# A change to a kernel

A Trainium2 kernel in raw Bass. Each change is traced through the code before it is run; then its result is given, and at the end why.

## The inputs

From the reference program:

~~~python
D_MODEL = 2048
BATCH = 1
SEQ = 256
DEPTH = 1
HEAD_DIM = 128
DIL_GROUPS = ((128, 1), (512, 4), (2048, 16))
HEADS_PER_DIL_GROUP = 4
N_HEADS_A = HEADS_PER_DIL_GROUP * len(DIL_GROUPS)
N_HEADS_B = 4
WIDTH_A = N_HEADS_A * HEAD_DIM
WIDTH_B = N_HEADS_B * HEAD_DIM
A_OUT = HEADS_PER_DIL_GROUP * HEAD_DIM
D_IN = 3 * WIDTH_A + 3 * WIDTH_B + 2 * D_MODEL
D_FF = 5632
CONV_WIDTH = 3
PLE_DIM = 256
BLOCK = 128
RMS_EPS = 1e-6
ALIBI_MAX = 8.0
N_Q_HEADS = 16
N_KV_HEADS = 2
HEAD_DIM_2 = 64
Q_PER_KV = N_Q_HEADS // N_KV_HEADS
WINDOW = 128
ATTN_WIDTH = N_Q_HEADS * HEAD_DIM_2
KV_WIDTH = N_KV_HEADS * HEAD_DIM_2
SSM_GROUP = 16
SSM_GROUPS = 32
SSM_WIDTH = SSM_GROUP * SSM_GROUPS
SSM_STATE = 64
DT_MIN = 0.001
DT_MAX = 0.1
IN_COLS = ATTN_WIDTH + 2 * KV_WIDTH + SSM_WIDTH + 2 * D_MODEL
NEG_BIG = -1e30
_drawn_inputs = setup_inputs
def setup_inputs(seed=0):
    out = dict(first_inputs(seed))
    for name, value in second_inputs(seed + 1).items():
        if name != "x":
            out[name + "_2"] = value
    return out
def setup_inputs(seed=0):
    import zlib
    import numpy as np
    out = dict(_drawn_inputs(seed))
    spreads = {}
    factors = {'conv_b': 6.741,
     'attn_norm_g_2': 8.0,
     'b_in_2': 8.0,
     'attn_sinks_2': 8.0,
     'ssm_a_re_2': 64.0,
     'ssm_a_im_2': 64.0,
     'ssm_log_dt_2': 64.0,
     'ssm_b_re_2': 64.0,
     'ssm_b_im_2': 64.0,
     'ssm_c_re_2': 64.0,
     'ssm_c_im_2': 64.0,
     'b_glu_2': 8.0,
     'ffn_norm_g_2': 5.733,
     'conv_b_2': 8.0,
     'final_norm_g_2': 7.775}
    for name, (base, spread) in spreads.items():
        noise = np.random.default_rng([zlib.crc32(name.encode()), seed]).standard_normal(out[name].shape)
        drawn = base * np.exp(spread * noise) if base else spread * noise
        out[name] = __import__('jax').numpy.asarray(drawn.astype(out[name].dtype))
    for name, factor in factors.items():
        out[name] = (out[name] * factor).astype(out[name].dtype)
    return out
~~~

## The kernel

This version passes the check below. Parts that the changes do not touch are left out, as marked.

~~~python
import math
from contextlib import ExitStack
import numpy as np
import concourse.bass as bass
from concourse import mybir
F32 = mybir.dt.float32
F32R = mybir.dt.float32r
I32 = mybir.dt.int32
ALU = mybir.AluOpType
ACT = mybir.ActivationFunctionType
AX = mybir.AxisListType
P = 128
TOK = 256
D = 2048
DT = D // P
FF = 5632
FT = FF // P
# ... lines 18 to 25 left out
QA, KA, VA, QB, KB, VB, GATE_A, GATE_B = 0, 12, 24, 36, 40, 44, 48, 64
# ... lines 27 to 61 left out
class Stage:
    def __init__(self, name, slots, bodies, x, x_ready, evac):
        self.name, self.slots, self.bodies = name, slots, bodies
        self.x, self.x_ready, self.evac = x, x_ready, evac
        self.crossed, self.spare, self.late, self.hi_first = (), None, {}, None
        self.written_out, self.left_first = 1, 0
        self.banks, self.lag = None, 1
        self.pieces = [-(-kt // PIECE_KT) for _, _, kt, _ in slots]
        self.ppb = sum(self.pieces)
        assert self.ppb % RING == 0
    def walk(self, first):
        crossed = self.crossed if first else ()
        return list(crossed) + [(s, j) for s, n in enumerate(self.pieces) for j in range(n) if (s, j) not in crossed]
    def through(self, i, s):
        if isinstance(i, int) and i == 0:
            return max(n for n, (at, _) in enumerate(self.walk(True)) if at == s) + 1
        return i * self.ppb + sum(self.pieces[:s + 1])
def place(stages):
    piece = group = 0
    done = {"act": 0, "dve": 0}
    owner, before, last = [], [], {}
    for st in stages:
        st.piece0, st.group0, st.evac0 = piece, group, done[st.evac]
# ... lines 85 to 94 left out
    for st in stages:
        st.owner, st.before = owner, before
    return piece, group
def build(nc, a, out):
    with ExitStack() as ctx:
        def sb(name, shape, dt=F32, scope=ctx):
            return scope.enter_context(nc.sbuf_tensor(name, shape, dt))
        def sem(name):
            return ctx.enter_context(nc.semaphore(name))
        hT = sb("hT", [P, DT, TOK])
        with ExitStack() as scope:
            m2T = sb("m2T", [P, DT, TOK], scope=scope)
        act_hi = sb("act_hi", [P, DT, TOK], F32R)
# ... lines 108 to 121 left out
        pT = sb("pT", [P, 2, TOK])
        rstd = sb("rstd", [P, TOK])
        small_c = sb("small_c", [P, 2])
        half_b = sb("half_b", [P, PROJ2 - GATE_AT])
        sinks = sb("sinks", [P, HEADS_2])
        ssm, ssm_i = sb("ssm", [P, 30, STATE_TILES]), sb("ssm_i", [P, STATE_TILES], I32)
# ... lines 128 to 134 stand in the diff
        def param(name, j):
            return par[:, PAR[name][0] + j:PAR[name][0] + j + 1]
        def param_at(name, j):
            return par[:, bass.ds(PAR[name][0] + j, 1)]
        ident, ones, tri = table("ident"), table("ones"), table("tri")
        ONES_AT = TAB["ones"][0]
        def over(kept, *buffers):
# ... lines 142 to 147 left out
        T = TOK
# ... lines 149 to 153 left out
        mT, eT, tmp, sg, sq_x = over(
# ... lines 155 to 157 left out
        pooled = lambda n: n - (n > 2)
# ... lines 159 to 163 left out
        p_hi, p_lo = over(2 * FT * T, ("p_hi", [P, 2, T], F32R), ("p_lo", [P, 2, T], F32R))
# ... lines 165 to 171 left out
        vtok = tab[:, 2 * BLK:2 * BLK + T].rearrange("p (k c) -> p k c", k=2)
        turn_t = tab[:, 2 * BLK + T:2 * BLK + 3 * T].rearrange("p (k t) -> p k t", k=2)
        x2_hi, x2_lo, glu_v, glu_g = over(
            PROJ2 * T, ("x2_hi", [P, 16, T], F32R), ("x2_lo", [P, 16, T], F32R), ("glu_v", [P, 4, T]), ("glu_g", [P, 4, T]))
# ... lines 176 to 181 stand in the diff
        ps_o = ctx.enter_context(nc.psum_tensor("ps_o", [P, 512], F32))
        ps_n = ctx.enter_context(nc.psum_tensor("ps_n", [P, 512], F32))
        x_landed = [sem(f"x_landed{i}") for i in range(4)]
        par_landed, tab_landed, p_landed = sem("par_landed"), sem("tab_landed"), sem("p_landed")
# ... lines 186 to 189 left out
        piece_used = sem("piece_used")
        evacuated = {"act": sem("evac_act"), "dve": sem("evac_dve")}
        x_hi_ready = sem("x_hi_ready")
        split_ready = sem("split_ready")
        f_ready = sem("f_ready")
        consts, halved = sem("consts"), sem("halved")
        gained = sem("gained")
        resid_ready = sem("resid_ready")
# ... lines 198 to 203 stand in the diff
        gates_open = sem("gates_open")
        gated, gated_hi = sem("gated"), sem("gated_hi")
        biased_ready = sem("biased_ready")
# ... lines 207 to 228 left out
        def cols(w, kt, x0, step, at=0):
            return (a[w], lambda i: i * (step // G * P) + at // G * P, kt, x0)
        def main_x(first):
            return lambda j: (split_ready, first + j + 1)
        act_x, f_x, p_x = (act_hi, act_lo), (f_hi, f_lo), (p_hi, p_lo)
# ... lines 234 to 240 stand in the diff
        sum_split = at
        STORES = ((0, 1), (1, 1), (2, 2), (4, 4), (8, 4), (12, 2), (14, 1), (15, 1))
        tiles = lambda w, ts: [cols(w, 16, 0, 0, t * P) for t in ts]
        branch1 = [s for k in range(2) for s in
                   (cols("w_branch_a", 4, 0, 2 * G, k * G), cols("w_branch_b", 4, 4, 2 * G, k * G))]
        branch2 = [s for k in range(4) for s in
                   (cols("w_branch_attn_2", 8, 0, 4 * G, k * G), cols("w_branch_ssm_2", 4, 12, 4 * G, k * G))]
        pair = lambda w: [cols(w, 16, 0, 2 * G), cols(w, 16, 0, 2 * G, G)]
        quad = lambda w, kt: [cols(w, kt, 0, 4 * G, k * G) for k in range(4)]
        st_in = Stage("in", pair("w_in"), QB // 4, act_x, main_x(SPLIT["mix"]), "dve")
        st_mix = Stage("mix", tiles("w_in", range(QB, QB + 36, 2)), 1, act_x, None, "dve")
        st_rest = Stage("rest", [cols("w_in", 16, 0, 2 * G, (QB + 36) * P), cols("w_in", 16, 0, 2 * G, (QB + 38) * P)],
                        2, act_x, None, "dve")
        st_branch = Stage("branch", branch1, 4, (y_hi, y_lo), lambda j: (split_ready, SPLIT["y1"] + 2), "dve")
        st_out = Stage("out", pair("w_out"), 4, act_x, main_x(SPLIT["merged"]), "act")
        st_up = Stage("up", [cols("w_up", 16, 0, 2 * G, at) for at in (0, FF, G, FF + G)], 11, act_x,
# ... lines 257 to 263 stand in the diff
        st_glu = Stage("glu", [cols("w_glu_2", 4, 8, 0, k * G) for k in range(4)], 1, (x2_hi, x2_lo),
                       lambda j: (split_ready, SPLIT["ssm_y"] + 1), "act")
        st_in2c = Stage("in2c", tiles("w_in_2", ORDER_2[21:]), 1, act_x, None, "dve")
        st_branch2 = Stage("branch2", branch2, 2, (x2_hi, x2_lo), lambda j: (split_ready, SPLIT["ssm"] + 1), "dve")
        st_out2 = Stage("out2", pair("w_out_2"), 4, act_x, main_x(SPLIT["merged2"]), "dve")
# ... lines 269 to 275 stand in the diff
        st_in.crossed, st_in.spare, st_in.written_out, st_in.hi_first = ACROSS, ps_a, 2, 0
        st_in.late = {13: [(0, 0)], 14: [(0, 1)], 15: [(1, 0)]}
        st_up.crossed, st_up.spare, st_up.hi_first = ACROSS, ps_a, 8
# ... lines 279 to 285 stand in the diff
        place(stages)
        def bodies(eng, st, body):
            end = st.bodies - st.left_first
            for i in range(st.written_out):
# ... lines 290 to 295 left out
        def bank_of(st, i, s):
            if st.spare and isinstance(i, int) and i == 0 and s < 2:
                return st.spare[s]
            if st.banks is not None:
                kind, n = st.banks[s % len(st.banks)]
                return (bank if kind == "bank" else ps_t)[n]
            return bank[(st.group0 + s) % 2]
        def with_epilogue(eng, st, piece, epilogue, beside=None, carried=None, carry_at=None, ahead=0, late=None):
# ... lines 304 to 331 left out
        def _(sp):
            sp.dma_start(par[:, 0:DT], a["params"][:, 0:DT]).then_inc(first_landed, 16)
            for st in stages:
                def states(n):
# ... lines 336 to 351 left out
                    for m in which(at_rot, STATE_TILES, n):
                        if m >= ROT_RING:
                            sp.wait_ge(x_ready, m - ROT_RING + 1)
                            sp.wait_ge(x_im_ready, m - ROT_RING + 1)
                        sp.wait_ge(rot_kept[m % 2], 16 * (m // 2 + 1))
                        sp.dma_start(rot[:, m % ROT_RING, :, :].rearrange("p i t -> p (i t)"), rot_dram[m, :, :]
                                     ).then_inc(rot_landed[m % ROT_RING], 16)
                    for m in which(at_stack, STATE_TILES, n):
                        if m < 2:
                            continue
                        sp.wait_ge(u_split, m // 8 + 1)
                        if m >= STATE_RING:
                            sp.wait_ge(v_ready, m - STATE_RING + 1)
                        stack_u(sp, m)
                def matrices(n):
                    for c in which(lambda c: at_chunk(c) - 3, 4, n):
                        sp.wait_ge(piece_used, st_down.piece0)
                        if c:
                            sp.wait_ge(b_split, c)
                        sp.dma_start(b_raw[0:96, :, :], a["bc_pad"][0:96, 4 * c:4 * c + 4, 0:TOK]).then_inc(b_raw_landed, 16)
                    if n == 20:
                        sp.dma_start(c_raw[:, :, :], a["bc_pad"][:, :, TOK:]).then_inc(c_raw_landed, 16)
                def body(i, first, st=st):
                    at_row = [col(i) if isinstance(i, int) else sp.snap(col(i)) for _, col, _, _ in st.slots]
                    for at, (s, j) in enumerate(st.walk(first)):
# ... lines 377 to 380 left out
                        if not (first and st.piece0 + at < RING):
                            sp.wait_ge(lo_ready, q - RING + 1)
                            sp.sem_inc(slots_freed, 1)
# ... lines 384 to 390 left out
                        if st is st_in and first and 1 <= at < 4:
                            if at == 1:
                                sp.wait_ge(x_landed[0], 16)
                            sp.dma_start(hT[:, 4 * at:4 * at + 4, :], a["xT"][:, 4 * at:4 * at + 4, :]
                                         ).then_inc(x_landed[at], 16)
                        if st is st_in and first and at == 4:
                            sp.dma_start(ones, a["tables"][:, ONES_AT:]).then_inc(ones_landed, 16)
                        if st is st_in and isinstance(i, int) and i == 1 and at == 2:
# ... lines 399 to 404 stand in the diff
            for n, (t, k) in enumerate(STORES):
                if n % 2 == 0:
                    sp.wait_ge(split_ready, at + n + 1)
                    sp.dma_start(out[:, t:t + k, :], hT[:, t:t + k, :]).then_inc(stored, 16)
            sp.wait_ge(stored, 16 * len(STORES))
        @block.tensor
        def _(pe):
            def mm(o, l, r, start, stop):
                return pe.matmul(o, l, r, start=start, stop=stop, skip_group_check=True)
            def stream(st, beside=None, inside=None):
                xh, xl = st.x
                def body(i, first):
                    for at, (s, j) in enumerate(st.walk(first)):
                        _, _, kt, x0 = st.slots[s]
                        ps = bank_of(st, i, s)
                        if j == 0 and isinstance(i, int):
                            before = st.before[st.group0 + i * len(st.slots) + s]
                            if before is not None:
                                eng, n = st.owner[before]
                                pe.wait_ge(evacuated[eng], n)
                        elif j == 0:
                            behind = 2 if st.banks is None else len(st.banks)
                            pe.wait_ge(evacuated[st.evac], st.evac0 + i * len(st.slots) + s + 1 - behind)
# ... lines 428 to 430 left out
                        if first and s == 0 and st.hi_first is not None:
# ... lines 432 to 435 left out
                            for t in range(n):
                                if t % 2 == 0:
                                    pe.wait_ge(x_hi_ready, st.hi_first + 2 * j + t // 2 + 1)
# ... lines 439 to 465 left out
                        if apart and j == st.pieces[s] - 1:
                            pe.wait_ge(lo_ready, q + 1)
                            for c in range(2):
# ... lines 469 to 476 left out
                                last.then_inc(piece_used if c else left_ready, 1)
# ... lines 478 to 493 left out
                        last.then_inc(piece_used, 1)
# ... lines 495 to 499 left out
            def sum_squares(n):
                if n == 0:
                    pe.wait_ge(ones_landed, 16)
                if n == 2:
                    pe.wait_ge(quarters_added, 1)
                    mm(ps_n[:, 0:TOK], ones, eT[:, 0, :], True, False)
                    mm(ps_n[:, 0:TOK], ones, eT[:, 1, :], False, True).then_inc(sum_ready, 1)
                    return
                if n in COLUMNS:
                    for k in range(3):
# ... lines 510 to 516 stand in the diff
                        for t in range(2):
                            last = mm(ps_n[:, t:t + 1], sq[:, t * P:(t + 1) * P], ones[:, 0:1], k == 0 and t == 0, k == 2)
                    last.then_inc(sum_ready, 1)
                    return
                pe.wait_ge(sq_used, 8 * pooled(n) + 7)
                mm(ps_n[:, 0:TOK], ones, sq_sum(n)[:, 0, :], True, False)
                pe.wait_ge(sq_ready, 8 * pooled(n) + 8)
                mm(ps_n[:, 0:TOK], ones, sq_slot(n, 1)[:, 0, :], False, False)
                mm(ps_n[:, 0:TOK], ones, sq_slot(n, 1)[:, 1, :], False, True).then_inc(sum_ready, 1)
            def spread_columns(n):
                pe.wait_ge(factors_ready, COLUMNS.index(n) + 1)
                for t in range(2):
                    last = mm(ps_n[:, TOK + t * P:TOK + (t + 1) * P], col[:, t:t + 1].to_broadcast([P, P]), ident, t == 0, t == 1)
                last.then_inc(spread, 1)
            def idle(n):
                for _ in range(n):
                    mm(ps_o[:, 0:TOK], ones, table("distw")[:, 0:TOK], True, True)
# ... lines 534 to 543 left out
            def mixer_1(n):
                if n == 4:
                    pe.wait_ge(evacuated["dve"], st_mix.evac0)
# ... lines 547 to 657 left out
            for _ in range(12):
                mm(ps_n[:, 0:TOK], rstd[:, 0:P], rstd[:, :], True, True)
            stream(st_in, sums_beside(0))
            pe.wait_ge(tab_landed, 16)
            stream(st_mix, None, mixer_1)
# ... lines 663 to 675 stand in the diff
            stream(st_glu)
            stream(st_in2c)
            stream(st_branch2)
            stream(st_out2)
# ... lines 680 to 685 left out
        def _(act):
            def hi(st):
                def piece(i, j, s):
# ... lines 689 to 691 left out
                    act.wait_ge(raw_landed[k], 16 * (st.piece0 // RING + j // RING + 1) + i * (16 * st.ppb // RING))
                    if not (isinstance(i, int) and q < RING):
                        act.wait_ge(piece_used, q - RING + 1)
                    act.activation(w_hi[:, k, 0:n, :], w_raw[:, k, 0:n, :], ACT.Copy).then_inc(hi_ready, 1)
                return piece
            def ahead(st, pieces):
                for at in pieces:
                    hi(st)(0, at, st.walk(True)[at][0])
            def stream(st, epilogue=None, beside=None, carried=None, carry_at=None, ahead=0, late=None):
                return with_epilogue(act, st, hi(st), epilogue, beside, carried, carry_at, ahead, late)
            def whole(st, i, s):
                act.wait_ge(piece_used, st.piece0 + st.through(i, s))
            def square(n, j, k, src):
# ... lines 705 to 714 stand in the diff
                    act.activation(dst[:, bass.ds(2 * pair, 2), :], ps, ACT.Copy).then_inc(evacuated["act"], 1)
                return ep
            def square_residual(st, n, done, done0):
                def ep(i, s):
                    pair = i * len(st.slots) + s
                    act.wait_ge(done, done0 + pair + 1)
                    square(n, pair, s % 2, hT[:, bass.ds(2 * pair, 2), :])
                return ep
            def root(n):
                act.wait_ge(sum_ready, n + 1)
                if n in COLUMNS:
                    act.activation(col, ps_n[:, 0:2], ACT.Sqrt, bias=eps[:, 0:1], scale=1.0 / D).then_inc(std_ready, 1)
                    return
                act.activation(rstd[:, :], ps_n[:, 0:TOK], ACT.Sqrt, bias=eps[:, 0:1],
                               scale=1.0 / D).then_inc(std_ready, 1)
# ... lines 730 to 736 stand in the diff
                if n == 0 and c == 0:
                    act.wait_ge(first_landed, 16)
# ... lines 739 to 745 stand in the diff
                for t in range(4 * c, 4 * c + 4):
                    if n == 2 and t == 4 * c + 2:
                        act.wait_ge(resid_ready, 2 * c + 2)
# ... lines 749 to 754 stand in the diff
                        round_up(n, piece)
                    if n == 0 and 4 <= piece < 11:
                        for j in ((0, 1) if piece == 4 else (piece - 3,)):
                            square(n, j, j % 2, hT[:, 2 * j:2 * j + 2, :])
# ... lines 759 to 761 left out
            def open_gates(st):
                def ep(i, s):
# ... lines 764 to 766 left out
                    act.wait_ge(evacuated["dve"], st_mix.evac0 + n + 1)
# ... lines 768 to 770 left out
            def round_gated(st):
                def ep(i, s):
                    if s % 2 == 1 or isinstance(i, int) and i == 0 and s == 0:
                        return
                    pair = i * 2 + s // 2 - 1
                    act.wait_ge(gated, pair + 1)
                    act.activation(act_hi[:, bass.ds(2 * pair, 2), :], proj1[:, bass.ds(GATE_A + 2 * pair, 2), :],
                                   ACT.Copy, scale=0.5).then_inc(gated_hi, 1)
                return ep
            def add_bias(st):
                def ep(i, s):
                    tile = ORDER_2[{st_in2: 0, st_in2b: 20, st_in2c: 21}[st] + s]
                    gate = tile >= GATE_AT
                    act.wait_ge(evacuated["dve"], st.evac0 + s + 1)
# ... lines 785 to 831 left out
            def mixer_2(n, last_ple):
# ... lines 833 to 841 left out
                if n in (10, 30):
                    pair = n // 30
# ... lines 844 to 861 left out
                for h in which(lambda h: at_head(h) + LEAD + 6, HEADS_2, n):
                    act.wait_ge(p_turned, 8 + h + 1)
                    act.activation(pT2_buf, ps_t[1][:, 0:BLK], ACT.Copy).then_inc(pt_kept, 1)
                for h in which(lambda h: at_head(h) + LEAD + 3, HEADS_2, n):
# ... lines 866 to 868 left out
                    act.activation(b[:, P:BLK], b[:, P:BLK], ACT.Copy, scale=small2[:, o + 11:o + 12]).then_inc(p_norm, 1)
                for h in which(lambda h: at_head(h) + LEAD + 8, HEADS_2, n):
                    if h % 2:
                        act.wait_ge(o_ready, 8 + h // 2 + 1)
                        act.activation(proj2[:, Q2 + h // 2, :], ps_n[:, 0:TOK], ACT.Copy).then_inc(o_kept, 1)
            def gelu_gate(st, base, func):
                def ep(i, s):
# ... lines 876 to 878 left out
                    act.wait_ge(evacuated["dve"], st.evac0 + 2 * i + 1)
# ... lines 880 to 883 left out
            act.dma_start(hT[:, 0:4, :], a["xT"][:, 0:4, :]).then_inc(x_landed[0], 16)
# ... lines 885 to 889 left out
            last = stream(st_rest, open_gates(st_rest), None, last)
            stream(st_branch, round_gated(st_branch), None, last)
            def last_gated(piece):
                if piece == 1:
# ... lines 894 to 900 stand in the diff
            act.wait_ge(sq_used, 8 * pooled(1) + 6)
            act.activation(sq_slot(1, 1)[:, 0, :], ps[:, 0:TOK], ACT.Square).then_inc(left_squared, 1)
            whole(st_out, end, 1)
# ... lines 904 to 916 stand in the diff
                        act.activation(eT[:, x, :], hT[:, x, :], ACT.Square).then_inc(quarter_squared, 1)
                if piece == 13:
                    root(2)
            last = stream(st_up, gelu_gate(st_up, 0, ACT.Gelu_apprx_tanh), beside_up, ahead=4)
            def scan_tables(n):
                for c in which(at_chunk, 4, n):
# ... lines 923 to 925 left out
                    act.activation(b_new[0:96, :, :], b_raw[0:96, :, :], ACT.Copy).then_inc(b_rounded, 1)
# ... lines 927 to 932 left out
                for m in which(at_store, STATE_TILES, n):
                    act.wait_ge(rot_ready, m + 1)
                    act.activation(rot_new[:, m % 2, NEG_SIN, :], rot_new[:, m % 2, SIN, :], ACT.Copy,
                                   scale=-1.0).then_inc(negated, 1)
                    act.wait_ge(negated, m + 1)
                    act.dma_start(rot_dram[m, :, :], rot_new[:, m % 2, :, :].rearrange("p i t -> p (i t)")
# ... lines 939 to 955 stand in the diff
                if not (isinstance(i, int) and n == 0):
                    act.wait_ge(ple_used, n)
                act.activation(sg[:, :, :], bank_of(st_gate, i, s)[:, :].rearrange("p (c t) -> p c t", c=2),
                               ACT.Sigmoid).then_inc(evacuated["act"], 1)
# ... lines 960 to 972 left out
            def glu(i, s):
                whole(st_glu, i, s)
                dst, func = (glu_v, ACT.Identity) if s < 2 else (glu_g, ACT.Sigmoid)
# ... lines 976 to 979 left out
                last.then_inc(evacuated["act"], 1)
# ... lines 981 to 986 left out
            def square_and_weigh(i, s):
                square_6(i, s)
                act.drain()
                pair = i * len(st_down2.slots) + s
# ... lines 991 to 996 left out
            act.wait_ge(sq_used, 8 * pooled(6) + 6)
            act.wait_ge(left_added, 1)
            act.activation(sq_slot(6, 1)[:, 0, :], hT[:, 14, :], ACT.Square).then_inc(left_squared, 1)
            act.wait_ge(evacuated["dve"], st_down2.evac0 + 8)
            act.activation(sq_slot(6, 1)[:, 1, :], hT[:, 15, :], ACT.Square).then_inc(sq_ready, 1)
# ... lines 1002 to 1006 left out
            for n, (t, k) in enumerate(STORES):
                if n % 2:
                    act.wait_ge(split_ready, sum_split + n + 1)
                    act.dma_start(out[:, t:t + k, :], hT[:, t:t + k, :]).then_inc(stored, 16)
        @block.vector
        def _(dve):
# ... lines 1013 to 1021 left out
            def ahead(st, pieces):
                for at in pieces:
                    lo(st)(0, at, st.walk(True)[at][0])
            def stream(st, epilogue=None, beside=None, carried=None, carry_at=None, ahead=0):
                return with_epilogue(dve, st, lo(st), epilogue, beside, carried, carry_at, ahead)
            def whole(st, i, s):
                dve.wait_ge(piece_used, st.piece0 + st.through(i, s))
            def split(src, hi, lo):
# ... lines 1030 to 1040 stand in the diff
            over_tokens = rstd[:, :].unsqueeze(1).to_broadcast([P, 2, TOK])
            def round_off(n, c):
                rounded = {0: 0, 2: 8, 3: 16, 4: 24, 5: 32}[n] + 2 * c
                gain = {0: "g_mix_pre", 2: "g_ffn_pre", 3: None, 4: "attn_norm_g_2", 5: "ffn_norm_g_2"}[n]
                if gain is None:
                    x = slice(4 * c, 4 * c + 4)
                    dve.wait_ge(x_hi_ready, rounded + 2)
                    dve.tensor_tensor(act_lo[:, x, :], hT[:, x, :], act_hi[:, x, :].bitcast(F32),
                                      ALU.subtract).then_inc(split_ready, 1)
                    return
                for t in range(4 * c, 4 * c + 4):
                    if t % 2 == 0:
                        dve.wait_ge(x_hi_ready, rounded + t % 4 // 2 + 1)
                    last = dve.scalar_tensor_tensor(out=act_lo[:, t, :], in0=hT[:, t, :], scalar=param(gain, t),
                                                    in1=act_hi[:, t, :].bitcast(F32), op0=ALU.mult, op1=ALU.subtract)
                last.then_inc(split_ready, 1)
            def round_off_beside(n, ahead=None):
                def beside(piece):
                    if piece < 3:
                        if ahead and piece < 2:
                            ahead(piece + 2)
                        round_off(n, piece + 1)
                    if piece == 7 and n != 3:
# ... lines 1064 to 1071 stand in the diff
                    dve.tensor_tensor(t, src[:, x, :], over, ALU.mult)
                    dve.drain()
                    dve.tensor_tensor(hT[:, x, :], hT[:, x, :], t, ALU.add).then_inc(resid_ready, k // 2)
            def scaled_to(st, dst, pair0=0):
                def ep(i, s):
                    whole(st, i, s)
                    t = (pair0 + i * len(st.slots) + s) * 2
                    dve.tensor_tensor(dst[:, bass.ds(t, 2), :],
                                      bank_of(st, i, s)[:, :].rearrange("p (c t) -> p c t", c=2),
                                      over_tokens, ALU.mult).then_inc(evacuated["dve"], 1)
# ... lines 1082 to 1250 left out
            def mixer_2(n):
# ... lines 1252 to 1258 left out
                if n in (9, 30):
                    pair = n // 30
# ... lines 1261 to 1363 left out
            def gated_sum_1(i, s):
# ... lines 1365 to 1368 left out
                pair = i * 2 + s // 2
# ... lines 1370 to 1397 left out
            def scaled_pairs(st, at):
                def ep(i, s):
                    whole(st, i, s)
                    t = ORDER_2[at + s]
                    dve.tensor_tensor(proj2[:, t:t + 2, :], bank_of(st, i, s)[:, :].rearrange("p (c t) -> p c t", c=2),
                                      over_tokens, ALU.mult).then_inc(evacuated["dve"], 1)
                return ep
            def ffn(st, base, w, b, tiles, value_conv):
                def ep(i, s):
# ... lines 1407 to 1409 left out
                    pair = ps[:, :].rearrange("p (c t) -> p c t", c=2)
# ... lines 1411 to 1413 left out
                    if s == 0:
                        conv(gate_y, ps, w, b, 2 * i, tiles).then_inc(evacuated["dve"], 1)
                        return
                    if value_conv:
                        conv(val_y, ps, w, b, 2 * i + FT, tiles).then_inc(evacuated["dve"], 1)
# ... lines 1419 to 1421 left out
                    else:
                        dve.tensor_tensor(val_y[:, :, :], pair, over_tokens, ALU.mult).then_inc(evacuated["dve"], 1)
# ... lines 1424 to 1427 left out
                    split(val_y[:, :, :], f_hi[:, bass.ds(2 * i, 2), :], f_lo[:, bass.ds(2 * i, 2), :]).then_inc(f_ready, 1)
                return ep
            def add_to_residual(st):
                def ep(i, s):
                    whole(st, i, s)
                    h = hT[:, bass.ds((i * len(st.slots) + s) * 2, 2), :]
                    dve.tensor_tensor(h, h, bank_of(st, i, s)[:, :].rearrange("p (c t) -> p c t", c=2),
                                      ALU.add).then_inc(evacuated["dve"], 1)
# ... lines 1436 to 1441 stand in the diff
                dve.drain()
                dve.tensor_tensor(h, h, sg[:, :, :], ALU.add).then_inc(ple_used, 1)
            dve.memset(rstd[:, :], 0.0).then_inc(zeros, 1)
# ... lines 1445 to 1458 left out
            at_b = PAR["b_in_2"][0] + GATE_AT
            dve.tensor_scalar(half_b[:, :], par[:, at_b:at_b + PROJ2 - GATE_AT], 0.5, None, ALU.mult).then_inc(halved, 1)
            last = stream(st_mix, scaled_to(st_mix, proj1, QB // 2), mixer_1, last)
# ... lines 1462 to 1477 stand in the diff
                    round_off(2, 2)
                if piece == 5:
                    normed(mT, 0, 3)
# ... lines 1481 to 1488 left out
                if piece == 9:
                    dve.tensor_tensor(eT[:, 0:4, :], eT[:, 0:4, :], eT[:, 8:12, :], ALU.add)
                    dve.drain()
                    dve.tensor_tensor(eT[:, 0:2, :], eT[:, 0:2, :], eT[:, 2:4, :], ALU.add).then_inc(quarters_added, 1)
# ... lines 1493 to 1495 left out
            def beside_down(n):
                if n == 8:
                    dve.wait_ge(p_landed, 16)
                    dve.drain()
                    split(pT[:, :, :], p_hi[:, :, :], p_lo[:, :, :]).then_inc(split_ready, 1)
# ... lines 1501 to 1507 left out
                    output_matrices(n - 31)
                if n in (39, 42):
                    turn_tables((n - 39) // 3)
# ... lines 1511 to 1525 stand in the diff
                    fed(1)
                if piece == 1:
                    round_off(3, 1)
# ... lines 1529 to 1540 left out
            split(proj2[:, U2:U2 + 4, :], x2_hi[:, 8:12, :], x2_lo[:, 8:12, :]).then_inc(split_ready, 1)
            def beside_glu(piece):
                if piece in (1, 3):
# ... lines 1544 to 1546 left out
                    split(proj2[:, Q2 + 4 * c:Q2 + 4 * c + 4, :], x2_hi[:, 4 * c:4 * c + 4, :],
                          x2_lo[:, 4 * c:4 * c + 4, :]).then_inc(split_ready, 1)
            stream(st_glu, None, beside_glu, last)
            def gate_glu(piece):
                if piece == 2:
                    dve.wait_ge(evacuated["act"], st_glu.evac0 + 4)
                    dve.tensor_tensor(glu_v[:, :, :], glu_v[:, :, :], glu_g[:, :, :], ALU.mult)
                    dve.drain()
                    split(glu_v[:, :, :], x2_hi[:, 12:16, :], x2_lo[:, 12:16, :]).then_inc(split_ready, 1)
# ... lines 1556 to 1580 left out
        def _(pool):
            def add_squares(n, then=None):
                for j in range(7):
# ... lines 1584 to 1586 left out
                    else:
                        pool.wait_ge(sq_used, 8 * pooled(n) + j)
# ... lines 1589 to 1624 left out
            def add_gained(n, src, gain, st, beside=None):
                def scale(j):
                    pool.wait_ge(evacuated["act"], st.evac0 + j + 1)
                    for t in (2 * j, 2 * j + 1):
                        last = pool.tensor_scalar(src[:, t, :], src[:, t, :], param(gain, t), None, ALU.mult)
                    last.then_inc(gained, 1)
                    if beside:
# ... lines 1632 to 1643 stand in the diff
            for n in (5, 6):
                add_squares(n)
def tables():
    t = np.zeros((P, TAB_COLS), np.float32)
# ... lines 1648 to 1651 left out
        at, n = TAB[name]
# ... lines 1653 to 1666 left out
        at, n = PAR[name]
# ... lines 1668 to 1710 left out
~~~

## The check

Each version is built for the chip and then run in the instruction-level simulator with its race detector on. The run must end, and the outputs must be finite and agree with the reference within bounds. A version can fail by a data race, a semaphore race, a deadlock, NaN or inf, wrong values, a read of memory that it has not written, or a refusal by the build. The simulator fills memory that was never written with NaN and refuses most reads of bytes that still belong to an earlier tile.

## Change 1, to the kernel above

~~~diff
--- before.py
+++ after.py
@@ -128,7 +128,7 @@
         col = sb("col", [P, 8])[:, 0:2]
         half_bias = lambda j: half_b[:, j:j + 1]
         eps, one = small_c[:, 0:1], small_c[:, 1:2]
-        COLUMNS = (1, 6)
+        COLUMNS, APART = (1, 3, 6), (1, 6)
         def table(name):
             at, n = TAB[name]
             return tab[:, at:at + n]
@@ -176,6 +176,7 @@
         rot_dram = nc.dram_tensor("rot_kept", (STATE_TILES, P, 3 * TOK), F32, kind="Internal").ap()
         b_dram = nc.dram_tensor("b_kept", (STATE_TILES, 96, TOK), F32, kind="Internal").ap()
         c_dram = nc.dram_tensor("c_kept", (P, STATE_TILES * 64), F32, kind="Internal").ap()
+        e_dram = nc.dram_tensor("e_kept", (P, 8 * TOK), F32, kind="Internal").ap()
         bank = [ctx.enter_context(nc.psum_tensor(f"bank{i}", [P, 512], F32)) for i in range(2)]
         ps_a = [ctx.enter_context(nc.psum_tensor(f"ps_a{i}", [P, 512], F32)) for i in range(2)]
         ps_t = [ctx.enter_context(nc.psum_tensor(f"ps_t{i}", [P, 512], F32)) for i in range(2)]
@@ -198,6 +199,8 @@
         sq_ready, sq_used = sem("sq_ready"), sem("sq_used")
         sum_ready, std_ready = sem("sum_ready"), sem("std_ready")
         factors_ready, spread = sem("factors_ready"), sem("spread")
+        factors_kept, normalized = sem("factors_kept"), sem("normalized")
+        e_kept, e_landed = sem("e_kept"), sem("e_landed")
         left_ready, left_added, left_squared = sem("left_ready"), sem("left_added"), sem("left_squared")
         quarter_squared, quarters_added = sem("quarter_squared"), sem("quarters_added")
         gate_act = sem("gate_act")
@@ -234,7 +237,7 @@
         G = GROUP
         SPLIT = {}
         at = 0
-        for name, n in (("mix", 4), ("y1", 2), ("merged", 4), ("ffn", 4), ("ple_in", 1), ("ple_gate", 4),
+        for name, n in (("mix", 4), ("y1", 2), ("ple_a", 1), ("merged", 4), ("ffn", 4), ("ple_in", 1), ("ple_gate", 4),
                         ("mix2", 4), ("ssm_y", 1), ("attn2", 2), ("ssm", 1), ("merged2", 4), ("ffn2", 4)):
             SPLIT[name] = at
             at += n
@@ -257,7 +260,9 @@
                       main_x(SPLIT["ffn"]), "dve")
         st_up.banks, st_up.lag = (("bank", 0), ("bank", 1), ("turn", 0), ("turn", 1)), 2
         st_down = Stage("down", quad("w_down", FT), 2, f_x, lambda j: (f_ready, 2 * j + 2), "act")
-        st_ple = Stage("ple", quad("w_ple_in", 2), 2, p_x, main_x(SPLIT["ple_in"]), "act")
+        st_ple_a = Stage("ple_a", quad("w_ple_in", 2), 1, p_x, main_x(SPLIT["ple_a"]), "act")
+        st_ple = Stage("ple", [cols("w_ple_in", 2, 0, 0, (4 + k) * G) for k in range(4)], 1, p_x,
+                       main_x(SPLIT["ple_in"]), "act")
         st_gate = Stage("ple_gate", pair("w_ple_gate"), 4, act_x, main_x(SPLIT["ple_gate"]), "act")
         st_in2 = Stage("in2", tiles("w_in_2", ORDER_2[:20]), 1, act_x, main_x(SPLIT["mix2"]), "dve")
         st_in2b = Stage("in2b", tiles("w_in_2", ORDER_2[20:21]), 1, act_x, None, "dve")
@@ -269,7 +274,7 @@
         st_up2 = Stage("up2", [cols("w_up_2", 16, 0, G, FF), cols("w_up_2", 16, 0, G)], 22, act_x,
                        main_x(SPLIT["ffn2"]), "dve")
         st_down2 = Stage("down2", quad("w_down_2", FT), 2, f_x, lambda j: (f_ready, 22 + 2 * j + 2), "dve")
-        stages = [st_in, st_mix, st_rest, st_branch, st_out, st_up, st_down, st_ple, st_gate,
+        stages = [st_in, st_mix, st_rest, st_branch, st_out, st_ple_a, st_up, st_down, st_ple, st_gate,
                   st_in2, st_in2b, st_glu, st_in2c, st_branch2, st_out2, st_up2, st_down2]
         for st in (st_up, st_gate, st_up2):
             st.crossed = CROSSED
@@ -279,7 +284,6 @@
         st_up.late = {13: [(0, 0)], 15: [(0, 1)]}
         st_down.written_out = 2
         st_out.left_first = st_down2.left_first = 1
-        st_ple.written_out, st_ple.late = 2, {g + 3: [(g // 4, g % 4)] for g in range(5)}
         st_gate.crossed, st_gate.spare, st_gate.written_out, st_gate.hi_first = ACROSS, ps_t, 2, 16
         st_up2.spare, st_up2.written_out = ps_t, 2
         st_in2.crossed, st_in2.spare, st_in2.hi_first = ACROSS, ps_t, 24
@@ -399,6 +403,10 @@
                             sp.dma_start(par[:, DT:], a["params"][:, DT:]).then_inc(par_landed, 16)
                         if st is st_in and isinstance(i, int) and i == 1 and at == 5:
                             sp.dma_start(tab[:, 0:ONES_AT], a["tables"][:, 0:ONES_AT]).then_inc(tab_landed, 16)
+                        if st is st_gate and first and at == 2:
+                            sp.wait_ge(e_kept, 16)
+                            sp.wait_ge(piece_used, st_ple.piece0)
+                            sp.dma_start(eT[:, 0:8, :].rearrange("p k t -> p (k t)"), e_dram).then_inc(e_landed, 16)
                         if st is st_mix and at == 0:
                             sp.dma_start(pT[:, :, :], a["pT"]).then_inc(p_landed, 16)
                 bodies(sp, st, body)
@@ -510,7 +518,10 @@
                         if k == 0:
                             pe.wait_ge(sq_used, 8 * pooled(n) + 7)
                         if k == 1:
-                            pe.wait_ge(left_squared, COLUMNS.index(n) + 1)
+                            if n in APART:
+                                pe.wait_ge(left_squared, APART.index(n) + 1)
+                            else:
+                                pe.wait_ge(sq_ready, 8 * pooled(n) + 8)
                         if k == 2:
                             pe.wait_ge(sq_ready, 8 * pooled(n) + 8)
                         sq = sq_slot(n, 1)[:, k - 1, :] if k else sq_sum(n)[:, 0, :]
@@ -663,13 +674,12 @@
             stream(st_rest)
             stream(st_branch)
             stream(st_out)
-            sum_squares(1)
-            idle(1)
-            spread_columns(1)
-            idle(5)
+            stream(st_ple_a, lambda piece: sum_squares(1) if piece == 0 else None,
+                   lambda piece: spread_columns(1) if piece == 0 else None)
             stream(st_up, sums_beside(2))
             stream(st_down)
-            stream(st_ple, lambda piece: sum_squares(3) if piece == 0 else None)
+            stream(st_ple, lambda piece: sum_squares(3) if piece == 0 else None,
+                   lambda piece: spread_columns(3) if piece == 0 else None)
             stream(st_gate)
             stream(st_in2, None, mixer_2)
             stream(st_in2b)
@@ -705,10 +715,10 @@
                 if not (n == 0 and isinstance(j, int) and j < 2):
                     act.wait_ge(sq_used, 8 * pooled(n) + j - 1)
                 act.activation(sq_slot(n, k), src, ACT.Square).then_inc(sq_ready, 1)
-            def copy_to(st, dst, norm=None):
+            def copy_to(st, dst, norm=None, pair0=0):
                 def ep(i, s):
                     whole(st, i, s)
-                    pair = i * len(st.slots) + s
+                    pair = i * len(st.slots) + s + pair0
                     ps = bank_of(st, i, s)[:, :].rearrange("p (c t) -> p c t", c=2)
                     if norm is not None:
                         square(norm, pair, s % 2, ps)
@@ -730,7 +740,7 @@
             def round_up(n, c):
                 ready, st, gain = {0: ((x_landed[c], 16), st_in, "g_mix_pre"),
                                    2: ((resid_ready, 2 * c + 1), st_up, "g_ffn_pre"),
-                                   3: ((resid_ready, 8 + 2 * c + 2), st_gate, None),
+                                   3: ((resid_ready, 8 + (2 * c + 2 if c else 1)), st_gate, None),
                                    4: ((ple_used, 2 * c + 2), st_in2, "attn_norm_g_2"),
                                    5: ((evacuated["dve"], st_out2.evac0 + 2 * c + 2), st_up2, "ffn_norm_g_2")}[n]
                 act.wait_ge(*ready)
@@ -739,7 +749,12 @@
                 if n in (4, 5):
                     act.wait_ge(piece_used, st.piece0 - 3 + c)
                 elif n:
-                    act.wait_ge(piece_used, (st_down if n == 3 else st).piece0)
+                    act.wait_ge(piece_used, (st_down if n == 3 else st_ple_a).piece0)
+                if gain is None and c == 0:
+                    for t in (0, 2):
+                        act.wait_ge(resid_ready, 8 + t // 2 + 1)
+                        act.activation(act_hi[:, t:t + 2, :], hT[:, t:t + 2, :], ACT.Copy).then_inc(x_hi_ready, 1)
+                    return
                 if gain is None:
                     act.activation(act_hi[:, 4 * c:4 * c + 4, :], hT[:, 4 * c:4 * c + 4, :], ACT.Copy).then_inc(x_hi_ready, 2)
                     return
@@ -749,6 +764,9 @@
                     last = act.activation(act_hi[:, t, :], hT[:, t, :], ACT.Copy, scale=param(gain, t))
                     if t % 2:
                         last.then_inc(x_hi_ready, 1)
+            def keep_factors(n):
+                act.wait_ge(spread, COLUMNS.index(n) + 1)
+                act.activation(rstd[:, :], ps_n[:, TOK:], ACT.Copy).then_inc(factors_kept, 1)
             def norm_beside(n):
                 def beside(piece):
                     if piece < 4:
@@ -894,7 +912,7 @@
                     round_gated(st_branch)(st_branch.bodies, 0)
             last = stream(st_out, copy_to(st_out, mT, 1), last_gated)
             act.preload_act_table(ACT.Sqrt)
-            ahead(st_up, range(3))
+            ahead(st_ple_a, range(3))
             end = st_out.bodies - 1
             ps = bank_of(st_out, end, 1)
             act.wait_ge(left_ready, 1)
@@ -904,13 +922,27 @@
             act.activation(sq_slot(1, 1)[:, 1, :], ps_t[1][:, TOK:], ACT.Square).then_inc(sq_ready, 1)
             act.activation(mT[:, 14, :], ps[:, 0:TOK], ACT.Copy)
             act.activation(mT[:, 15, :], ps_t[1][:, TOK:], ACT.Copy).then_inc(evacuated["act"], 1)
+            ahead(st_ple_a, (3,))
+            ahead(st_up, (0,))
             root(1)
+            ple_a_copy = copy_to(st_ple_a, eT)
+            ple_a_copy(0, 0)
+            keep_factors(1)
+            ahead(st_up, (1,))
+            ple_a_copy(0, 1)
+            round_up(2, 0)
+            ahead(st_up, (2,))
+            ple_a_copy(0, 2)
             ahead(st_up, (3,))
-            round_up(2, 0)
+            ple_a_copy(0, 3)
+            act.wait_ge(evacuated["act"], st_ple_a.evac0 + 4)
+            act.dma_start(e_dram, eT[:, 0:8, :].rearrange("p k t -> p (k t)")).then_inc(e_kept, 16)
             round_up(2, 1)
             def beside_up(piece):
                 if piece in (5, 7):
                     round_up(2, (piece - 1) // 2)
+                if piece == 7:
+                    act.wait_ge(e_kept, 16)
                 if piece in (7, 8):
                     for c in (2 * piece - 14, 2 * piece - 13):
                         x = slice(4 * c, 4 * c + 4)
@@ -939,17 +971,20 @@
                                   ).then_inc(rot_kept[m % 2], 16)
             last = stream(st_down, copy_to(st_down, m2T, 3), scan_tables, last)
             act.preload_act_table(ACT.Sqrt)
-            ple_copy = copy_to(st_ple, eT)
-            stream(st_ple, ple_copy, lambda piece: root(3) if piece == 4 else None, last, 2)
-            ple_copy(1, 1)
+            ple_copy = copy_to(st_ple, eT, None, 4)
+            stream(st_ple, None, None, last, 2)
             ahead(st_gate, (0,))
+            root(3)
+            ple_copy(0, 0)
+            keep_factors(3)
+            ahead(st_gate, (1,))
+            ple_copy(0, 1)
             round_up(3, 0)
-            ahead(st_gate, (1,))
-            ple_copy(1, 2)
             ahead(st_gate, (2,))
-            ple_copy(1, 3)
+            ple_copy(0, 2)
+            ahead(st_gate, (3,))
+            ple_copy(0, 3)
             round_up(3, 1)
-            ahead(st_gate, (3,))
             def ple(i, s):
                 whole(st_gate, i, s)
                 n = i * 2 + s
@@ -1030,11 +1065,14 @@
                 dve.tensor_copy(hi, src)
                 dve.drain()
                 return dve.tensor_tensor(lo, src, hi.bitcast(F32), ALU.subtract)
-            def root(n):
+            def root(n, between=None):
                 dve.wait_ge(std_ready, n + 1)
                 if n in COLUMNS:
                     dve.reciprocal(col, col).then_inc(factors_ready, 1)
-                    dve.wait_ge(spread, COLUMNS.index(n) + 1)
+                    if between:
+                        between()
+                    else:
+                        dve.wait_ge(spread, COLUMNS.index(n) + 1)
                     return
                 dve.reciprocal(rstd[:, :], rstd[:, :])
                 dve.drain()
@@ -1064,8 +1102,14 @@
                         root(n)
                 return beside
             def normed(src, n, c, parts=1):
+                if c:
+                    x = slice(4 * c, 4 * c + 4)
+                    dve.wait_ge(normalized, 6 * n + 2 * c)
+                    dve.tensor_tensor(hT[:, x, :], hT[:, x, :], src[:, x, :], ALU.add).then_inc(resid_ready, 2)
+                    return
                 k = 4 // parts
-                over = (rstd[:, :] if n else ps_n[:, TOK:]).unsqueeze(1).to_broadcast([P, k, TOK])
+                over = rstd[:, :].unsqueeze(1).to_broadcast([P, k, TOK])
+                dve.wait_ge(factors_kept, n + 1)
                 for at in range(0, 4, k):
                     x, t = slice(4 * c + at, 4 * c + at + k), tmp[:, c % 2, at:at + k, :]
                     dve.wait_ge(gained, 8 * n + 2 * c + (at + k) // 2)
@@ -1436,6 +1480,8 @@
                 return ep
             def ple(i, s):
                 n = i * 2 + s
+                if isinstance(i, int) and n == 0:
+                    dve.wait_ge(e_landed, 16)
                 dve.wait_ge(evacuated["act"], st_gate.evac0 + n + 1)
                 h = hT[:, bass.ds(2 * n, 2), :]
                 dve.tensor_tensor(sg[:, :, :], sg[:, :, :], eT[:, bass.ds(2 * n, 2), :], ALU.mult)
@@ -1462,16 +1508,20 @@
             dve.wait_ge(ob_kept, HEADS_B)
             split(proj1[:, QA:QA + 4, :], y_hi[:, 0:4, :], y_lo[:, 0:4, :]).then_inc(split_ready, 1)
             split(proj1[:, QB:QB + 4, :], y_hi[:, 4:8, :], y_lo[:, 4:8, :]).then_inc(split_ready, 1)
+            dve.wait_ge(p_landed, 16)
+            split(pT[:, :, :], p_hi[:, :, :], p_lo[:, :, :]).then_inc(split_ready, 1)
             last = stream(st_rest, scaled_to(st_rest, proj1, QB // 2 + 18), None, last)
             last = stream(st_branch, gated_sum_1, None, last)
             stream(st_out, None, lambda piece: gated_low(7, True) if piece == 2 else None, last, 0)
-            ahead(st_up, range(3))
-            root(1)
+            stream(st_ple_a)
+            root(1, lambda: ahead(st_up, (0,)))
             normed(mT, 0, 0, 2)
             round_off(2, 0)
+            ahead(st_up, (1,))
             normed(mT, 0, 1)
+            ahead(st_up, (2,))
+            round_off(2, 1)
             ahead(st_up, (3,))
-            round_off(2, 1)
             normed(mT, 0, 2)
             def beside_up(piece):
                 if piece == 4:
@@ -1511,15 +1561,11 @@
             last = stream(st_down, None, beside_down, last)
             def fed(c):
                 normed(m2T, 1, c)
-            def beside_ple(piece):
-                if piece == 4:
-                    root(3)
-                if piece == 6:
-                    fed(0)
-            stream(st_ple, None, beside_ple)
+            stream(st_ple)
+            root(3, lambda: ahead(st_gate, (0,)))
+            normed(m2T, 1, 0, 2)
             for k in range(2):
                 dve.wait_ge(rot_kept[k], 16 * (STATE_TILES // 2))
-            ahead(st_gate, (0,))
             round_off(3, 0)
             def beside_gate(piece):
                 if piece == 0:
@@ -1632,12 +1678,21 @@
                         beside(j)
                 add_squares(n, scale)
             add_squares(0)
+            def normalize(n, src):
+                pool.wait_ge(factors_kept, n + 1)
+                pool.drain()
+                over = rstd[:, :].unsqueeze(1).to_broadcast([P, 2, TOK])
+                for pair in range(2, 8):
+                    x = src[:, 2 * pair:2 * pair + 2, :]
+                    pool.tensor_tensor(x, x, over, ALU.mult).then_inc(normalized, 1)
             add_gained(1, mT, "g_mix_post", st_out)
+            normalize(0, mT)
             def turned(j):
                 first, end = {2: (0, 5), 3: (5, 10), 4: (10, 16)}.get(j, (0, 0))
                 for n in range(first, end):
                     rotations(n)
             add_gained(3, m2T, "g_ffn_post", st_down, turned)
+            normalize(1, m2T)
             add_squares(4, lambda j: pool.memset(cz[:, :, :, :], 0.0).then_inc(cz_zero, 1) if j == 6 else None)
             for n in range(STATE_TILES):
                 imaginary(n)
~~~

### Trace

1. The hunks, in order.
   - `COLUMNS` gains 3, and `APART = (1, 6)` is new.
   - `e_dram` (P × 2048 F32) and four semaphores are added: `factors_kept`, `normalized`, `e_kept`, `e_landed`.
   - `SPLIT` gains `ple_a` (one increment after `y1`).
   - Stage `ple` is cut into `ple_a` (column groups 0 to 3, before `up`) and `ple` (groups 4 to 7). The old `ple.late` goes.
   - SP reloads `eT[:, 0:8]` at gate piece 2.
   - PE: column sums for n = 3, with both spreads moved into the ple streams.
   - ACT: `copy_to` gets `pair0`. `round_up(3, 0)` runs in halves. `keep_factors` copies `ps_n[:, TOK:]` into `rstd`. The order around `out`, `up`, `ple` and `gate` changes.
   - DVE: `root` takes `between`. `normed` for c ≥ 1 only adds. `ple` waits for `e_landed`. `pT` is also split early.
   - Pool: `normalize` scales pairs 2 to 7 in place.

2. Do the split counts still meet their waits? DVE posts mix 4, y1 2, then the new `split(pT...)` 1, which is `SPLIT["ple_a"]` = 6, so `main_x` waits for 7. Merged starts at 7, ffn at 11, `ple_in` at 15. The `beside_down` split at n == 8 follows the four ffn round-offs and gives 16. `sum_split` takes the larger total by itself. The counts agree.

3. Are piece and slot numbers intact? `ple_a` has four slots with kt = 2, hence four pieces, and so has the new `ple`. The old `ple` had two bodies of four, so the total is unchanged. `(4 + k) * G` gives row offset `(4 + k) * P`, and `quad` at i = 0 gives `k * P`; together they cover the eight groups. `pair0=4` sends the second half to tiles 8 to 15. `st.written_out` 1 with one body keeps i an int.

4. Can the queues around n = 1 stop each other? ACT: ple_a 0–2, the two final squares with `left_squared` and `sq_ready`, the last evacuation, ple_a 3, up 0, `root(1)`. Up 0 reuses the ring slot of ple_a 0, so it needs that piece used. PE's ple_a 0 can run, then `sum_squares(1)`, which needs squares already posted. `spread_columns(1)` waits for `factors_ready` 1, which needs ACT `root(1)` and DVE `root(1)`. DVE comes there after the four ple_a low parts, whose high parts ACT issued earlier. This holds if the `inside` call of piece 0 follows that piece's `piece_used` increment; the lines that call it are left out.

5. After `root(1)`: ACT copies group 0, then `keep_factors(1)`, up 1, group 1, `round_up(2, 0)`. PE group 2 needs the bank of group 0, freed by the first copy. DVE needs `factors_kept` 1 for `normed(mT, 0, 0, 2)`, posting `resid_ready` 1 and 2; ACT's waits are 1 and 2. DVE's up 1 needs ACT's up 1, already earlier. `normed(mT, 0, 1)` needs `normalized` 2 from Pool, which needs only `factors_kept`. No cycle appears.

6. n = 3: ACT's carried down copy sits at ple piece 2 and needs down and, for its square, Pool's `sq_used`. PE's `sum_squares(3)` waits for `sq_used` 8·pooled + 7 and `sq_ready` 8·pooled + 8, the same completion counts as its row-sum form. ACT then takes gate 0 (ple piece 0 used) and `root(3)`. `COLUMNS.index` gives `factors_ready` and `spread` 2. For n = 6 both become 3, while `left_squared` stays 2 through `APART`. These agree.

7. `normalized`: six increments per call. First call c = 1, 2, 3 wait for 2, 4, 6; second for 8, 10, 12. `resid_ready` gets 2 per c, so 8 per call. `round_up(3, 1)` waits for 12 = 8 + 2 + 2. Halves of `round_up(3, 0)` wait for 9 and 10 and post 1 each to `x_hi_ready`, two in all as before. `round_off(3, 0)` waits for 18.

8. Is `rstd` overwritten under Pool? `keep_factors(1)` follows the spread, itself after DVE's `root(1)`, so DVE's earlier readers are done. The next ACT write, `root(2)`, waits for sum 3; that needs `quarters_added`, after DVE's `normed(mT, 0, 3)`, which waited for `normalized` 6. For n = 3, c = 3 waits for 12 before the gate sums. Both close.

9. `m2T` was freed before `act_hi` of equal size was taken, so they may share bytes. ACT writes `act_hi` tiles 0–1 only after the first half of `normed` consumed them; for c ≥ 1 `resid_ready` follows the DVE add, which follows Pool's write. With equal layout no tile is overwritten early.

10. Pool legality: `normalize` reads SBUF `rstd`, not `ps_n`; the Trainium skill's PSUM page bars GpSimd from PSUM. `pool.drain()` separates it from the gain writes, and each core keeps its own partitions. DVE likewise now reads `rstd`.

11. PSUM bank `ps_n`: sums occupy columns 0–1, the spread 256–511. ACT reads the sums before `std_ready`, and PE writes the spread only after `factors_ready`. The start flag clears bits, not data, by the PSUM page. The next PE writes there, sum 2 and later sum 4, sit behind `factors_kept` through DVE. No bank is shared at one time.

12. `eT` round trip: ACT waits for its own four evacuations before the store. `beside_up(7)` waits `e_kept` 16 before squares overwrite `eT`. SP waits for `e_kept` and for all of down used; PE's and DVE's square reads precede that. ACT's later copies touch tiles 8–15, disjoint. DVE waits `e_landed` 16 at n == 0, where i is an int because gate has two bodies written out. The DMA page's rule of waiting for the full 16 is kept.

13. Early `p_hi`/`p_lo` now live from `rest` to `ple_a`, beside `y_hi`, `y_lo`, `proj1` and `mT`. They start at offset 2·44·256 = 22528 floats; `proj1`, if 80 tiles from 0, ends at 20480. Where `y_lo` and `mT` lie is in omitted lines, so an overlap is neither shown nor excluded. Beside `eT`, the passing code already read `p` while copying there.

14. Forecast: the printed counts, orders and lifetimes close. The riskiest printed access is the reload of `eT[:, 0:8]`, closed by `sp.wait_ge(e_kept, 16)`, `sp.wait_ge(piece_used, st_ple.piece0)` and `dve.wait_ge(e_landed, 16)`. The early `p` buffers and the place of the `inside` call remain the doubts. A pass is expected.

Verdict before the run: it passes the check (chance of passing: 71 in 100).

### Result

The version passed the check. It also gave the right result on a Trainium2 chip.

## Why change 1 passed

A near version failed with a data race:

~~~text
PsumBankConflict: PSUM bank conflict (core 0): DVE READ(ps_n) and the earlier Activation READ(ps_n) both use PSUM bank 7, partitions 0-31, and nothing orders them: the earlier instruction is Activation instruction #344 and engine DVE is only synchronized with Activation instructions through #342.
Prior Instruction I-18338 : ACT Activation wait:S[spread]>=1 out=[dt.float32@rstd_set:[[256, 128], [1, 256]]] in=[dt.float32@ps_n_set+256:[[512, 128], [1, 256]], 0, 1, 0] func=ActivationFunctionType.Copy  update:S[factors_kept]++1
[cut]
~~~

From that version to this one:

~~~diff
--- before.py
+++ after.py
@@ -1072,5 +1072,6 @@
                     if between:
                         between()
-                    dve.wait_ge(spread, COLUMNS.index(n) + 1)
+                    else:
+                        dve.wait_ge(spread, COLUMNS.index(n) + 1)
                     return
                 dve.reciprocal(rstd[:, :], rstd[:, :])
@@ -1108,5 +1109,6 @@
                     return
                 k = 4 // parts
-                over = ps_n[:, TOK:].unsqueeze(1).to_broadcast([P, k, TOK])
+                over = rstd[:, :].unsqueeze(1).to_broadcast([P, k, TOK])
+                dve.wait_ge(factors_kept, n + 1)
                 for at in range(0, 4, k):
                     x, t = slice(4 * c + at, 4 * c + at + k), tmp[:, c % 2, at:at + k, :]
~~~

The place most easily broken is PSUM tensor `ps_n` just after the spread. ACT's `keep_factors` reads `ps_n[:, TOK:]` into `rstd`, and DVE's `normed` needs the same factors at about that time.

The near version left `over = ps_n[:, TOK:]` in `normed`. Its message names the pair: a DVE read of `ps_n` and the earlier ACT read, instruction #344, `in=[dt.float32@ps_n_set+256...]`, both in bank 7, partitions 0-31. DVE was synchronized with ACT only through #342. The copy's own increment, `factors_kept`, was not waited for before that read.

The deciding rule is in the Trainium skill's PSUM page and in the message: two engines may not use one bank and quadrant at once, reads against reads included. That both only read the factors does not excuse it.

In this version `normed` takes `over = rstd[:, :]` and first runs `dve.wait_ge(factors_kept, n + 1)`. DVE therefore no longer touches `ps_n` here, and the wait also orders its read of `rstd` behind ACT's write. Pool's `normalize` waits on the same semaphore and reads SBUF.

In the kernel before the change, DVE read `ps_n` for n = 0 after waiting for `spread`. ACT had no `keep_factors` copy to meet it.

The trace in hindsight. The forecast was right. Steps 10 and 11 decided it: for n = 1 and 3 DVE reads `rstd`, so ACT alone reads the spread columns, and the next PE sums sit behind `factors_kept` through DVE. The case closes by those facts, though the trace never set the DVE and ACT reads of `ps_n` side by side as the main risk.



Recounted: `normalized` 2, 4, 6 then 8, 10, 12; `resid_ready` 9, 10, 12; `spread` 2 for n = 3 and 3 for n = 6; 2·44·256 = 22528.

Steps 4 and 13 rested on left-out lines: where `inside` is called, and where `y_lo`, `mT` and `proj1` lie. The pass settles both doubts for this version, without showing those lines.

To carry over. When a change makes a second engine copy a PSUM region out, find every other engine that still reads that bank and check that something, such as a wait on the copy's own increment, orders the two, even when both only read.
